# A change to a kernel

A Trainium2 kernel in raw Bass. Each change is traced through the code before it is run; then its result is given, and at the end why.

## The inputs

From the reference program:

~~~python
D_MODEL = 1024
BATCH = 1
SEQ = 256
DEPTH = 2
CTX_LEN = 256
GRID_W = 64
N_MOD = 6
CONV_DIM = 512
CONV_K = 31
MLA_HEADS = 8
Q_LORA = 384
KV_LORA = 256
QK_NOPE = 64
QK_ROPE = 32
V_HEAD = 64
QK_HEAD = QK_NOPE + QK_ROPE
AXIS_PAIRS = QK_ROPE // 4
ROPE_THETA = 10000.0
SOFTMAX_SCALE = 1.0 / math.sqrt(QK_HEAD)
Q_BLOCK = 128
GMLP_DIM = 512
GMLP_GROUPS = 8
GMLP_GROUP_DIM = GMLP_DIM // GMLP_GROUPS
CHUNK = 128
N_BRANCH = 3
COL_Q = 2 * CONV_DIM
COL_KV = COL_Q + Q_LORA
COL_KR = COL_KV + KV_LORA
COL_GM = COL_KR + QK_ROPE
COL_GATE = COL_GM + 2 * GMLP_DIM
IN_DIM = COL_GATE + N_BRANCH * D_MODEL
D_FF = 2816
N_EXPERTS = 8
TOP_K = 2
D_FF_EXPERT = 3584
MOE_BLOCK = 128
N_DENSE_LAYERS = (DEPTH + 1) // 2
N_MOE_LAYERS = DEPTH // 2
RMS_EPS = 1e-6
LN_EPS = 1e-5
kernel_name = "hybrid_conv_mla_gmlp_moe_dit"
~~~

The reference program's inputs, by name, type and shape:

~~~text
x: float32 [1, 256, 1024]
c: float32 [1, 1024]
ctx: float32 [1, 256, 1024]
c_ctx: float32 [1024]
w_mod: float32 [2, 1024, 6144]
b_mod: float32 [2, 6144]
norm_g: float32 [2, 4, 1024]
w_in: float32 [2, 1024, 5792]
b_gate: float32 [2, 3072]
conv_dw: float32 [2, 31, 512]
conv_db: float32 [2, 512]
conv_ln_g: float32 [2, 512]
conv_ln_b: float32 [2, 512]
w_conv_out: float32 [2, 512, 1024]
q_norm_g: float32 [2, 384]
w_uq: float32 [2, 384, 768]
kv_norm_g: float32 [2, 256]
w_ukv: float32 [2, 256, 1024]
w_attn_out: float32 [2, 512, 1024]
gmlp_ln_g: float32 [2, 512]
gmlp_ln_b: float32 [2, 512]
w_spatial: float32 [2, 8, 128, 128]
b_spatial: float32 [2, 8, 128]
w_gmlp_out: float32 [2, 512, 1024]
w_out: float32 [2, 1024, 1024]
ffn_w13: float32 [1, 1024, 5632]
ffn_w2: float32 [1, 2816, 1024]
router_w: float32 [1, 1024, 8]
moe_w13: float32 [1, 8, 1024, 7168]
moe_w2: float32 [1, 8, 3584, 1024]
~~~

## The kernel

This version passes the check below. Parts that the changes do not touch are left out, as marked.

~~~python
from contextlib import ExitStack
import numpy as np
import concourse.bass as bass
from concourse import mybir
F32 = mybir.dt.float32
F32R = mybir.dt.float32r
I32 = mybir.dt.int32
U32 = mybir.dt.uint32
ACT = mybir.ActivationFunctionType
ALU = mybir.AluOpType
AX = mybir.AxisListType
P = 128
D = 1024
KD = D // P
LAT = 256
# ... lines 16 to 28 left out
EXPERTS = 8
FFE = 3584
SLOTS = 128
# ... lines 32 to 39 left out
SCALE = QK_HEAD ** -0.5
# ... lines 41 to 50 left out
NB = 7
HN = FFE // NB
KQ = HN // P
STEPS = []
for _q in range(1, NB + 1):
# ... lines 56 to 61 left out
    STEPS += [("w2", _q - 1, 0), ("w2", _q - 1, 1)]
STEPS.insert(STEPS.index(("a", NB - 1, 0)), ("gather", 0, 0))
def parts_of(kind):
# ... lines 65 to 70 stand in the diff
ECH = KD // 2 * HN
EN = 6 * NB
EN_LAST = len(LAST_CHUNKS)
ERAW = 6
ESPLIT = 6
BLOCKS_MIN, BLOCKS_MAX = 4, 11
BLOCKS = BLOCKS_MAX + 1
RC = 468
VECS = 6
# ... lines 80 to 86 left out
MOD_COL = 256
# ... lines 88 to 136 left out
SQ_ALL = 2 * (KD + 5 + 4 + 4 + KD + KD) + KD
# ... lines 138 to 145 left out
def build(nc, A, out):
    with ExitStack() as ctx:
        at = [16512]
        def place(name, shape, dt, where=None):
            size = 4 * int(np.prod(shape[1:]))
            if where is None:
                where = at[0]
                at[0] += (size + 31) // 32 * 32
            return nc.alloc_sbuf_tensor_at(name, shape, dt, offset=where)
        def sem(name):
            return ctx.enter_context(nc.semaphore(name))
        hres = place("hres", [P, KD, TOK], F32)
        par = [place(f"par{L}", [P, NPAR], F32) for L in range(LAYERS)]
        ident = place("ident", [P, P], F32)
        ones = place("ones", [P, P], F32)
        rope = place("rope", [P, LAT], F32)
# ... lines 162 to 164 left out
        eps = place("eps", [P, 2], F32)
        rstd = place("rstd", [P, TOK], F32)
        rdiag = rstd[:, 0:2 * P].rearrange("p (t q) -> p t q", t=2)
# ... lines 168 to 176 stand in the diff
        rinv = place("rinv", [P, 4], F32)
        rowmax = place("rowmax", [P, 2], F32)
        moe_base = at[0]
        cst = place("cst", [P, KD, 32], F32)
        cs32 = place("cs32", [P, KD, 2], F32, at[0] + 1024)
        modrow = [place(f"modrow{i}", [P, 256], F32) for i in range(2)]
        base = at[0]
# ... lines 184 to 197 left out
        at[0] = gm0
# ... lines 199 to 244 left out
        fT = place("fT", [P, KD, LAT], F32, ring_c[3])
        at[0] = ring_a[4] + 4 * ECH
        rc = place("rc", [P, RC], F32)
        hTl = place("hTl", [P, KQ, SLOTS], F32R, ring_a[4] + 4 * ECH)
        at[0] = ring_a[4] + 4 * ECH + 4 * HN
        rw = place("rw", [P, KD, EXPERTS], F32)
        rrp = place("rrp", [P, 2, BLOCKS], F32)
        wtp = place("wtp", [P, 2, BLOCKS + 1], F32)
        ids_f = place("ids_f", [P, BLOCKS], F32)
        ids_i = place("ids_i", [P, BLOCKS], I32)
        niter_i = place("niter_i", [P, 2], I32)
        assert at[0] <= ah_at, (at[0], ah_at)
        U = rc[:, 0:128]
        tri = rc[:, 128:400].rearrange("p (b c) -> p b c", b=17)
        eid16, thr16, roff16 = rc[:, 400:416], rc[:, 416:432], rc[:, 432:448]
# ... lines 260 to 272 stand in the diff
        oh1 = place("oh1", [P, 2, 8], F32)
        oh2 = place("oh2", [P, 2, 8], F32)
# ... lines 275 to 278 left out
        wt8 = place("wt8", [P, 2, 8], F32)
        wt16 = place("wt16", [P, 2, 2, 8], F32)
        valid = place("valid", [P, 2, 8], F32)
        bsel = place("bsel", [P, 16], F32)
        before = place("before", [P, 17], F32)
        assert at[0] <= r0 + 2 * 4 * HN, (at[0], r0)
# ... lines 285 to 291 stand in the diff
        S = place("S", [P, 2, SLOTS], F32, wsT_at)
# ... lines 293 to 299 stand in the diff
        acc_bank = ps[0:2]
        STAT, MISC = ps[2], ps[3]
        sc_bank = ps[4:6]
# ... lines 303 to 308 stand in the diff
        xt_landed = sem("xt_landed")
        layer_landed = sem("layer_landed")
# ... lines 311 to 317 left out
        dve_chain = sem("dve_chain")
# ... lines 319 to 327 left out
        sq_ready = sem("sq_ready")
# ... lines 329 to 359 left out
        e_lo = sem("e_lo")
        e_used = sem("e_used")
# ... lines 362 to 369 stand in the diff
        rank_psum = sem("rank_psum")
        niter_ready = sem("niter_ready")
# ... lines 372 to 377 left out
        silu_done = sem("silu_done")
        h_done = sem("h_done")
        hT_psum = sem("hT_psum")
        hT_hi = sem("hT_hi")
        hT_lo = sem("hT_lo")
        y_hi = sem("y_hi")
        y_lo = sem("y_lo")
        sct_psum = sem("sct_psum")
# ... lines 386 to 391 stand in the diff
            return par[L][:, c:c + n]
        def streams(n):
            return [(0, LAT, 0)] + ([(LAT, TOK, 1)] if n == TOK else [])
        def live(L):
            return TOK if L < LAYERS - 1 else LAT
        def mod_bank(v):
            return (STAT if v in MOD_ATT[0] + MOD_ATT[1] else sc_bank[v % 2])[:, 0:256]
# ... lines 399 to 424 left out
        def _(sp):
# ... lines 426 to 440 left out
            for c in range(total):
# ... lines 442 to 448 left out
                if c == RAW - 1:
                    sp.dma_start(ident[:], A["ident"]).then_inc(const_landed, 16)
# ... lines 451 to 460 left out
            sp.dma_start(rw[:], A["rw"]).then_inc(const_landed, 16)
# ... lines 462 to 468 left out
            with sp.Fori(0, n_last) as it:
                this = sp.value_load(ids_i[0:1, bass.ds(it, 1)], min_val=0, max_val=EXPERTS - 1)
                following = sp.value_load(ids_i[0:1, bass.ds(it + 1, 1)], min_val=0, max_val=EXPERTS - 1)
                for c in range(EN):
                    sp.wait_ge(e_lo, it * EN + (EPRE + c + 1))
# ... lines 474 to 477 left out
            for m in range(ERAW, EN_LAST):
                sp.wait_ge(e_lo, n_last * EN + (EPRE + m - ERAW + 1))
                fetch(A["moe"][bass.ds(this, 1)], stored(ECHUNKS.index(LAST_CHUNKS[m])), EPRE + m)
            sp.wait_ge(e_lo, n_last * EN + (EPRE + EN_LAST))
            for half in range(2):
                sp.wait_ge(fin_ready, KD // 2 * (half + 1))
                ks = slice(KD // 2 * half, KD // 2 * (half + 1))
                sp.dma_start(out[:, ks, :], hres[:, ks, 0:LAT]).then_inc(out_landed, 16)
            sp.wait_ge(out_landed, 32)
        @block.gpsimd
        def _(pool):
# ... lines 489 to 501 left out
            for i in range(MOD_ATT_1 * KD, LAYERS * VECS * KD):
                pool.wait_ge(mod_used, max(i - MOD_A + 1, MOD_ATT_1 * KD))
# ... lines 504 to 511 stand in the diff
            def mm3(dst, wh, wl, xh, xl, first, last):
                pe.matmul(dst, wh, xh, start=first, stop=False, skip_group_check=True)
                pe.matmul(dst, wh, xl, start=False, stop=False, skip_group_check=True)
                return pe.matmul(dst, wl, xh, start=False, stop=last, skip_group_check=True)
# ... lines 516 to 524 left out
            def column_tile(key, xh, xl, nk, ntok, off=0, acc=None, wait_x=None, signal=chunk_used):
                wh, wl = weights(key)
                b = bank(acc or key)
                for k in range(nk):
                    if wait_x is not None:
                        pe.wait_ge(x_lo, wait_x[k])
                    cols = slice(off + k * P, off + (k + 1) * P)
# ... lines 532 to 534 left out
            def column_pair(keys, xh, xl, wait_x, ntok):
                ws = [weights(key) for key in keys]
                bs = [bank(key) for key in keys]
                for k in range(KD):
                    pe.wait_ge(x_lo, wait_x[k])
                    cols = slice(k * P, (k + 1) * P)
# ... lines 541 to 561 left out
            def sum_squares(nk, src, ntok, quarters=False):
                stat_bank()
                if quarters:
                    for k in range(nk):
                        pe.wait_ge(sq_ready, n.next(sq_ready))
# ... lines 567 to 570 left out
                for k in range(nk):
                    pe.wait_ge(sq_ready, n.next(sq_ready))
# ... lines 573 to 605 left out
            for L in range(LAYERS):
# ... lines 607 to 618 left out
                else:
# ... lines 620 to 624 left out
                    for k in range(KD):
                        pe.wait_ge(sq_ready, n.next(sq_ready))
# ... lines 627 to 658 left out
                wh, wl = weights(("uk", L))
                for j in range(4):
                    b = bank(("uk", L, j))
                    for k in range(2):
                        cols = slice(k * 512 + j * P, k * 512 + (j + 1) * P)
# ... lines 664 to 666 left out
                def queries(j):
                    wh, wl = weights(("uq", L, j))
                    for hh_ in range(2):
                        b = bank(("uq", L, j, hh_))
                        for k in range(3):
                            cols = slice((k * 2 + hh_) * P, (k * 2 + hh_ + 1) * P)
# ... lines 673 to 686 left out
                def turn(u):
# ... lines 688 to 716 left out
                wh, wl = weights(("uv", L))
# ... lines 718 to 792 left out
                for f in range(8):
# ... lines 794 to 796 left out
                    if f >= 1:
                        pe.wait_ge(sq_ready, n.next(sq_ready))
                        add_squares(ysq[:, (f - 1) % 2, 0:nq], nq, f == 1, False).then_inc(ysq_used, 1)
                pe.wait_ge(sq_ready, n.next(sq_ready))
                add_squares(ysq[:, 1, 0:nq], nq, False, True).then_inc(sumsq_psum, 1)
                n.next(sumsq_psum)
                if L == 0:
# ... lines 804 to 808 left out
                    for k in range(KD):
                        pe.wait_ge(sq_ready, n.next(sq_ready))
# ... lines 811 to 822 left out
                if L == 0:
# ... lines 824 to 826 left out
                    for g, ng in enumerate(FF_GROUPS):
# ... lines 828 to 839 left out
                        for f in range(8):
# ... lines 841 to 843 left out
                            if g == 2 and f >= 1:
                                pe.wait_ge(sq_ready, n.next(sq_ready))
                                add_squares(fh[:, (f - 1) % 2, :], TOK, f == 1, False).then_inc(ysq_used, 1)
                        k0 += ng
                    pe.wait_ge(sq_ready, n.next(sq_ready))
                    add_squares(fh[:, 1, :], TOK, False, True).then_inc(sumsq_psum, 1)
                    n.next(sumsq_psum)
# ... lines 851 to 859 stand in the diff
                        k = 4 * half + i
# ... lines 861 to 872 stand in the diff
            pe.matmul(STAT[:, 8:16], ones[:], mask[:, 0, :], start=True, stop=False, skip_group_check=True)
            pe.matmul(STAT[:, 8:16], U[:], mask[:, 1, :], start=False, stop=True, skip_group_check=True)
            pe.matmul(STAT[:, 16:24], ones[:], mask[:, 0, :], start=True, stop=False, skip_group_check=True)
            pe.matmul(STAT[:, 16:24], ones[:], mask[:, 1, :], start=False, stop=True,
                      skip_group_check=True).then_inc(rank_psum, 1)
# ... lines 878 to 886 left out
            def product13(which, it, c, count):
                if count is not None:
                    pe.wait_ge((silu_done, h_done)[which], count)
                for k in range(KD):
                    if k % 4 == 0:
                        pe.wait_ge(e_lo, it * EN + (c + k // 4 + 1))
                    wh, wl = ehi[(c + k // 4) % ESPLIT], elo[(c + k // 4) % ESPLIT]
                    cols = slice(k % 4 * HN, (k % 4 + 1) * HN)
# ... lines 895 to 907 left out
            product13(1, 0, 2, None)
            pe.wait_ge(niter_ready, 1)
# ... lines 910 to 918 stand in the diff
                    cols = slice(half * 512, half * 512 + 512)
                    pe.matmul(b[:], STr[:, t, :], yh[:, cols], start=True, stop=False, skip_group_check=True)
                    pe.matmul(b[:], STr[:, t, :], yl[:, cols], start=False, stop=True,
                              skip_group_check=True).then_inc(sct_psum, 1)
            def iteration(it, steps):
                c = EPRE
                for kind, q, half in steps:
# ... lines 926 to 929 left out
                    elif kind == "gather":
                        pe.wait_ge(s_ready, it + 2)
                        pe.wait_ge(sct_done, it * 4 + 4)
                        gather()
                    elif kind == "turn":
                        pe.wait_ge(h_done, it * NB + (q + 1))
                        for i in range(KQ):
                            mm = pe.transpose(ps[4][:, i * P:(i + 1) * P], hq[:, i * P:(i + 1) * P], ident[:])
                        mm.then_inc(hT_psum, 1)
                    elif kind == "w2":
                        if half == 0:
                            pe.wait_ge(hT_lo, it * NB + (q + 1))
                        elif q == 0:
# ... lines 943 to 951 stand in the diff
                        if (kind, q) == ("a", NB):
                            pe.wait_ge(xg_lo, it * 2 + 4)
                        product13(("a", "g").index(kind), it, c, it * NB + q)
# ... lines 955 to 957 left out
            iteration(n_last, LAST_STEPS)
# ... lines 959 to 961 left out
            for pair in range(4):
                for i in range(2):
                    k = 2 * pair + i
                    for t in range(2):
                        mm = pe.matmul(ps[4 + pair][:, i * LAT + t * P:i * LAT + (t + 1) * P],
                                       macc[:, t, k * P:(k + 1) * P], rdiag[:, t, :], start=True, stop=True,
                                       skip_group_check=True)
                mm.then_inc(mt_psum, 1)
        @block.scalar
        def _(act):
            n = Counts()
            hi_done = [0]
            def round_to(c_last):
                while hi_done[0] <= min(c_last, len(CHUNK) - 1):
# ... lines 976 to 979 left out
                    nc.scalar.copy(whi[c % SPLIT][:], raw[c % RAW][:]).then_inc(w_hi, 1)
                    hi_done[0] += 1
            def chain(ins):
                ins.then_inc(act_chain, 1)
                act.wait_ge(act_chain, n.next(act_chain))
# ... lines 985 to 997 left out
            def root(ntok, inv_n, which):
                act.wait_ge(sumsq_psum, n.next(sumsq_psum))
                nc.scalar.activation(std[:, 0:ntok], STAT[:, 0:ntok], ACT.Sqrt, bias=eps[:, which:which + 1],
                                     scale=inv_n).then_inc(std_ready, 1)
            def affine_hi(which, ntok, dst, chunks_at=()):
                for k in range(KD):
                    if k in chunks_at:
                        round_to(hi_done[0])
                    for lo, hi, s in streams(ntok):
                        act.wait_ge(norm_t, n.next(norm_t))
                        nc.scalar.activation(dst[:, k, lo:hi], t16[:, k, lo:hi], ACT.Identity,
                                             bias=modT[:, s, 24 * which + k:24 * which + k + 1]).then_inc(x_hi, 1)
            def pre_squares(of_residual):
                for k in range(KD):
                    if of_residual:
                        act.wait_ge(res_ready, n.next(res_ready))
                    nc.scalar.activation(t16[:, k, :], hres[:, k, :], ACT.Square).then_inc(sq_ready, 1)
            def round_e(it, c):
                act.wait_ge(raw_e[c % ERAW], (it * (EN // ERAW) + (c // ERAW + 1)) * 16)
                if not (isinstance(it, int) and c < ESPLIT):
                    act.wait_ge(e_used, it * EN + (c - ESPLIT + 1))
                nc.scalar.copy(ehi[c % ESPLIT][:], eraw[c % ERAW][:]).then_inc(e_hi, 1)
            def copy_rows(v):
# ... lines 1021 to 1023 left out
                nc.scalar.copy(modrow[v % 2][:], mod_bank(v)).then_inc(mod_rows, 1)
# ... lines 1025 to 1027 left out
            for L in range(LAYERS):
# ... lines 1029 to 1044 left out
                def low_rank(t, name, ntok):
                    b, free = await_acc((name, L))
                    nc.scalar.copy(c32[:, t, 0:ntok], b[:, 0:ntok]).then_inc(free, 1)
                    act.wait_ge(free, ACC[(name, L)] // 2 + 1)
                    nc.scalar.activation(sq5[:, t, 0:ntok], c32[:, t, 0:ntok], ACT.Square).then_inc(sq_ready, 1)
# ... lines 1050 to 1064 left out
                nc.scalar.copy(krt[64:96, 0, LAT:TOK], b[64:96, LAT:TOK]).then_inc(sig_ready, 1)
                for t in range(3):
                    low_rank(2 + t, f"q{t}", nq)
                def low_norm(tiles, ntok, g_name):
                    for t in tiles:
                        act.wait_ge(norm_t, n.next(norm_t))
                        nc.scalar.copy(cnh[:, t, 0:ntok], sq5[:, t, 0:ntok]).then_inc(x_hi, 1)
# ... lines 1072 to 1082 left out
                for j in range(4):
# ... lines 1084 to 1086 left out
                    nc.scalar.copy(kT[0:64, 2 * j + 1, :], b[64:128, :]).then_inc(free, 1)
# ... lines 1088 to 1091 left out
                def take_queries(j):
                    for hh_ in range(2):
# ... lines 1094 to 1097 left out
                        nc.scalar.copy(qT_of(j)[0:64, hh_, 0:nq], b[0:64, 0:nq]).then_inc(sig_ready, 1)
                taken(act, ("ca", L, 3))
                take_queries(0)
                for t in range(4):
                    key = ("uv", L, t)
                    b, free = await_part(key, ("uv", L)) if t < 3 else await_acc(key, ("uv", L))
                    nc.scalar.copy(V[:, t, :], b[:]).then_inc(free, 1)
                for s in range(len(units) + 4):
                    if s and s % KD == 0 and s // KD <= len(MOD_ATT[L]):
                        copy_rows(MOD_ATT[L][s // KD - 1])
                    if 2 <= s <= len(units) + 1:
# ... lines 1109 to 1113 left out
                        nc.scalar.copy(pT[:, u % 2, 0:hi - lo], TB[:, 0:hi - lo]).then_inc(pt_ready, 1)
                    if s < len(units):
# ... lines 1116 to 1119 left out
                        nc.scalar.activation(pr[:, s % 2, 0:hi - lo], sc_bank[s % 2][:, 0:hi - lo], ACT.Exp,
                                             bias=negmax[:, s % 2:s % 2 + 1], scale=SCALE,
                                             accum_out=rsum[:, s % 2:s % 2 + 1]).then_inc(exp_ready, 1)
# ... lines 1123 to 1125 left out
                    if 3 <= s <= len(units) + 2:
# ... lines 1127 to 1130 left out
                        nc.scalar.activation(otok[:, t, 64 * h:64 * h + 64], o_bank[u % 2][:, 0:VH], ACT.Copy,
                                             scale=rinv[:, u % 4:u % 4 + 1]).then_inc(o_ready, 1)
                    if out_j is not None:
                        b = acc_bank[ACC[("ot", L, out_j)] % 2]
                        nc.scalar.copy(oh[:, out_j, 0:nq], b[:, 0:nq]).then_inc(x_hi, 1)
# ... lines 1136 to 1140 left out
                for i in range(4):
                    b, free = await_acc(("gu", L, i))
                    nc.scalar.activation(uT[:, i, 0:nq], b[:, 0:nq], ACT.Gelu_apprx_tanh).then_inc(free, 1)
                    if i == 0:
                        for k in range(4):
                            act.wait_ge(sub_ready, n.next(sub_ready))
                            nc.scalar.activation(sq4[:, k, 0:nq], vT[:, k, 0:nq], ACT.Square).then_inc(sq_ready, 1)
                    if i == 1:
                        root(nq, 1.0 / CONV, 1)
                    if i == 2:
                        for k in range(4):
                            act.wait_ge(norm_t, n.next(norm_t))
                            nc.scalar.activation(vT[:, k, 0:nq], vT[:, k, 0:nq], ACT.Identity,
                                                 bias=p_(L, "gmlp_ln_b", k),
                                                 scale=p_(L, "gmlp_ln_g", k)).then_inc(vt_ready, 1)
                round_to(CHUNK[("gu", L, 3)] + 2)
                for c in range(nq // P):
                    act.wait_ge(vt_psum, n.next(vt_psum))
                    nc.scalar.copy(vtok[:, c, :], TB[:]).then_inc(vtok_ready, 1)
                for i in range(4):
                    act.wait_ge(sub_ready, n.next(sub_ready))
                    nc.scalar.activation(sq4[:, i, 0:nq], cacc[:, i, 0:nq], ACT.Square).then_inc(sq_ready, 1)
                for i in range(4):
                    act.wait_ge(sp_done, 4 * L + i + 1)
                    nc.scalar.copy(gmh[:, i, 0:nq], uT[:, i, 0:nq]).then_inc(x_hi, 1)
                for f in range(8):
                    for b_ in range(3):
                        b, free = await_acc(("gate", L, f, b_))
                        nc.scalar.activation(gsig[:, b_, 0:nq], b[:, 0:nq], ACT.Sigmoid,
                                             bias=p_(L, "b_gate", 8 * b_ + f)).then_inc(free, 1)
                        if (f, b_) == (0, 0):
                            root(nq, 1.0 / CONV, 1)
                        if (f, b_) == (0, 1):
                            for i in range(4):
                                act.wait_ge(norm_t, n.next(norm_t))
                                nc.scalar.activation(vT[:, i, 0:nq], cacc[:, i, 0:nq], ACT.Silu,
                                                     bias=p_(L, "conv_ln_b", i),
                                                     scale=p_(L, "conv_ln_g", i)).then_inc(vt_ready, 1)
                                act.wait_ge(vt_ready, 8 * L + 4 + i + 1)
                                nc.scalar.copy(uch[:, i, 0:nq], vT[:, i, 0:nq]).then_inc(x_hi, 1)
                    round_to(CHUNK[("brg", L, f)] + 2)
                    act.wait_ge(norm_t, n.next(norm_t))
                    nc.scalar.copy(mh[:, f, 0:nq], msum[:, f % 2, 0:nq]).then_inc(x_hi, 1)
                for f in range(8):
                    b, free = await_acc(("out", L, f))
                    nc.scalar.copy(y16[:, f, 0:nq], b[:, 0:nq]).then_inc(free, 1)
# ... lines 1187 to 1189 left out
                    nc.scalar.activation(ysq[:, f % 2, 0:nq], y16[:, f, 0:nq], ACT.Square).then_inc(sq_ready, 1)
# ... lines 1191 to 1194 left out
                for k in range(KD):
                    act.wait_ge(res_ready, n.next(res_ready))
                    nc.scalar.activation(t16[:, k, 0:nq], hres[:, k, 0:nq], ACT.Square).then_inc(sq_ready, 1)
                root_quarters(nq)
                if L == 0:
# ... lines 1200 to 1203 left out
                    for g, ng in enumerate(FF_GROUPS):
                        for i in range(ng):
# ... lines 1206 to 1212 left out
                            nc.scalar.copy(hh[:, i, :], fh[:, k % 2, :]).then_inc(x_hi, 1)
                            if k == KD:
                                copy_rows(MOD_GAP + 2)
                        for f in range(8):
                            b, free = await_acc(("f2", g, f))
                            if g == 2:
# ... lines 1219 to 1221 left out
                                nc.scalar.activation(fh[:, f % 2, :], y16[:, f, :], ACT.Square).then_inc(sq_ready, 1)
# ... lines 1223 to 1225 left out
            round_e(0, 1)
            for k in range(KD):
# ... lines 1228 to 1235 stand in the diff
                    nc.scalar.copy(ftok(t, 4 * half, 4), ps[4 + 2 * t + half][:].rearrange("p (k f) -> p k f", k=4)
                                   ).then_inc(ft_ready, 1)
            def copy_gathered(k):
                for half in range(2):
                    act.wait_ge(g_psum, k + (half + 1))
                    nc.scalar.copy(xgh[:, 4 * half:4 * half + 4, :],
                                   ps[6 + half][:].rearrange("p (k s) -> p k s", k=4)).then_inc(xg_hi, 1)
            def copy_slots(k):
                act.wait_ge(st_psum, k)
                nc.scalar.copy(STr[:], MISC[:, 0:2 * P].rearrange("p (t s) -> p t s", t=2)).then_inc(st_ready, 1)
            def silu(it, c, count):
# ... lines 1247 to 1249 left out
                nc.scalar.activation(sact[:], acc_bank[0][:, 0:HN], ACT.Silu).then_inc(silu_done, 1)
# ... lines 1251 to 1262 left out
            n_iter = act.value_load(niter_i[0:1, 0:1], min_val=BLOCKS_MIN, max_val=BLOCKS_MAX)
            n_last = act.value_load(niter_i[0:1, 1:2], min_val=BLOCKS_MIN - 1, max_val=BLOCKS_MAX - 1)
            def round_next(it, c, steps):
                if steps is STEPS or c < EPRE + EN_LAST:
                    round_e(it, c)
            def iteration(it, steps):
                c = EPRE
                for kind, q, half in steps:
                    if (kind, half) == ("scatter", 1):
# ... lines 1272 to 1278 stand in the diff
                            act.wait_ge(e_used, it * EN + (c + 1))
                            act.wait_ge(sct_psum, it * 4 + 4)
                            nc.scalar.copy(yh[:, half * 512:half * 512 + 512], (STAT, MISC)[half][:]
                                           ).then_inc(y_hi, 1)
                    elif kind in ("a", "g"):
                        round_next(it, c + ESPLIT, steps)
                        if kind == "a":
                            silu(it, c, it * NB + q)
                        if (kind, q) == ("g", NB - 1) and steps is STEPS:
                            act.wait_ge(e_used, it * EN + (c + 2))
                            copy_gathered(it * 2 + 2)
                        round_next(it, c + ESPLIT + 1, steps)
                    c += parts_of(kind)
# ... lines 1292 to 1303 stand in the diff
            n = Counts()
            lo_done = [0]
            taps_left = []
            def rest_to(c_last):
                while lo_done[0] <= min(c_last, len(CHUNK) - 1):
                    c = lo_done[0]
                    dve.wait_ge(w_hi, c + 1)
                    dve.tensor_tensor(wlo[c % SPLIT][:], raw[c % RAW][:], whi[c % SPLIT][:].bitcast(F32),
                                      ALU.subtract).then_inc(w_lo, 1)
                    lo_done[0] += 1
            def chain(ins):
                ins.then_inc(dve_chain, 1)
                dve.wait_ge(dve_chain, n.next(dve_chain))
# ... lines 1317 to 1327 left out
            def invert_quarters(ntok):
                dve.wait_ge(std_ready, n.next(std_ready))
                dve.reciprocal(rstd[:, 0:ntok // 4], std[:, 0:ntok // 4]).then_inc(rs_ready, 1)
                dve.wait_ge(rb_psum, n.next(rb_psum))
            def lo_of(dst, x, hi_part):
                dve.wait_ge(x_hi, n.next(x_hi))
                dve.tensor_tensor(dst, x, hi_part.bitcast(F32), ALU.subtract).then_inc(x_lo, 1)
# ... lines 1335 to 1381 left out
            def modulation(L, lo, hi, turned=None):
                dve.wait_ge(modcol_done, turned or VECS * L + hi // 8)
                cols = column_bank(VECS * L + lo // 8)[:, MOD_COL:MOD_COL + 96].rearrange("p (m s) -> p s m", s=2)
# ... lines 1385 to 1389 left out
                for s in range(2):
                    for w in range(2):
                        scale, gate = slice(24 * w + 8, 24 * w + 16), slice(24 * w + 16, 24 * w + 24)
# ... lines 1393 to 1401 left out
            for L in range(LAYERS):
# ... lines 1403 to 1482 left out
                for s in range(len(units) + 4):
# ... lines 1484 to 1498 left out
                    if out_j is not None:
                        dve.wait_ge(x_hi, n.next(x_hi))
                        a = ACC[("ot", L, out_j)]
                        dve.tensor_tensor(ol[:, out_j, 0:nq], acc_bank[a % 2][:, 0:nq],
                                          oh[:, out_j, 0:nq].bitcast(F32), ALU.subtract).then_inc(acc_free[a % 2], 1)
# ... lines 1504 to 1509 left out
                def centre(x):
                    chain(dve.tensor_scalar(rstd[:, 0:nq], STAT[:, 0:nq], 1.0 / CONV, None, ALU.mult))
                    for i in range(4):
                        dve.tensor_tensor(x[:, i, 0:nq], x[:, i, 0:nq], rstd[:, 0:nq], ALU.subtract).then_inc(sub_ready, 1)
# ... lines 1514 to 1547 left out
                for f in range(8):
# ... lines 1549 to 1564 left out
                    dve.tensor_tensor(m0, m0, gsig[:, 2, 0:nq], ALU.add).then_inc(norm_t, 1)
# ... lines 1566 to 1571 left out
                if L == 0:
# ... lines 1573 to 1575 left out
                    for g, ng in enumerate(FF_GROUPS):
# ... lines 1577 to 1584 left out
                        for f in range(8):
# ... lines 1586 to 1588 left out
                            else:
                                dve.tensor_tensor(y16[:, f, :], b[:], y16[:, f, :], ALU.add).then_inc(free, 1)
# ... lines 1591 to 1599 left out
            def rest_e(it, c):
                dve.wait_ge(e_hi, it * EN + (c + 1))
                dve.tensor_tensor(elo[c % ESPLIT][:], eraw[c % ERAW][:], ehi[c % ESPLIT][:].bitcast(F32),
                                  ALU.subtract).then_inc(e_lo, 1)
            def rest_gathered(k):
                for half in range(2):
                    dve.wait_ge(xg_hi, k + (half + 1))
                    dve.tensor_tensor(xgl[:, 4 * half:4 * half + 4, :],
                                      ps[6 + half][:].rearrange("p (k s) -> p k s", k=4),
                                      xgh[:, 4 * half:4 * half + 4, :].bitcast(F32), ALU.subtract).then_inc(xg_lo, 1)
            def hidden(it, c, q):
                dve.wait_ge(e_used, it * EN + (c + 2))
                dve.wait_ge(silu_done, it * NB + (q + 1))
                dve.tensor_tensor(hq[:], acc_bank[1][:], sact[:], ALU.mult).then_inc(h_done, 1)
            def slots_of(x, col):
                dve.tensor_scalar(S[:, 0, :], iota[:], x[:, 0, col], None, ALU.is_equal)
                dve.tensor_scalar(S[:, 1, :], iota[:], x[:, 1, col], None, ALU.is_equal).then_inc(s_ready, 1)
            def per_token(x):
                return x.rearrange("p (o c) -> p o c", o=1).broadcast_to([P, 2, 8])
# ... lines 1619 to 1625 stand in the diff
            chain(dve.tensor_tensor(oh1[:], per_token(idx8), topf[:, :, 0:1].broadcast_to([P, 2, 8]), ALU.is_equal))
            chain(dve.tensor_tensor(oh2[:], per_token(idx8), topf[:, :, 1:2].broadcast_to([P, 2, 8]), ALU.is_equal))
            dve.tensor_tensor(mask[:], oh1[:], oh2[:], ALU.add).then_inc(mask_ready, 1)
            dve.wait_ge(mask_ready, 1)
            dve.tensor_tensor(ew[:, 0:2].rearrange("p (t o) -> p t o", o=1), top[:, :, 1:2], top[:, :, 0:1],
                              ALU.subtract).then_inc(e_exp, 1)
# ... lines 1632 to 1654 left out
            dve.tensor_scalar(niter_i[:, 1:2], before[:, 16:17], 1.0, None, ALU.subtract).then_inc(niter_ready, 1)
            dve.wait_ge(niter_ready, 1)
            def of_blocks(dst, src16):
                chain(dve.tensor_tensor(
                    prod[:], choose[:].rearrange("p (o b) c -> p o b c", o=1).broadcast_to([P, 2, BLOCKS, 16]),
                    src16.rearrange("p t (o r) e -> p t o (r e)", o=1).broadcast_to([P, 2, BLOCKS, 16]), ALU.mult))
                chain(dve.tensor_reduce(dst, prod[:], AX.X, ALU.add))
            chain(dve.tensor_tensor(rr16[:], rr[:].rearrange("p t (o e) -> p t o e", o=1).broadcast_to([P, 2, 2, 8]),
                                    roff16.rearrange("p (o r e) -> p o r e", o=1, r=2).broadcast_to([P, 2, 2, 8]),
                                    ALU.subtract))
            of_blocks(rrp[:], rr16[:])
# ... lines 1666 to 1671 stand in the diff
            chain(dve.tensor_scalar(ew[:, 4:6], ew[:, 2:4], 1.0, None, ALU.add))
            chain(dve.reciprocal(ew[:, 6:8], ew[:, 4:6]))
            chain(dve.tensor_tensor(ew[:, 4:6], ew[:, 2:4], ew[:, 6:8], ALU.mult))
            def of_tokens(x):
                return x.rearrange("p (t o) -> p t o", o=1).broadcast_to([P, 2, 8])
            chain(dve.tensor_tensor(oh1[:], oh1[:], of_tokens(ew[:, 6:8]), ALU.mult))
            chain(dve.tensor_tensor(oh2[:], oh2[:], of_tokens(ew[:, 4:6]), ALU.mult))
            chain(dve.tensor_tensor(wt8[:], oh1[:], oh2[:], ALU.add))
# ... lines 1680 to 1689 stand in the diff
                    dve.wait_ge(sct_psum, it * 4 + (m + 1))
                    dve.scalar_tensor_tensor(macc[:, t, cols], ps[5 + m % 3][:], wtp[:, t, bass.ds(it, 1)],
                                             macc[:, t, cols], ALU.mult, ALU.add).then_inc(sct_done, 1)
            def rest_next(it, c, steps):
                if steps is STEPS or c < EPRE + EN_LAST:
                    rest_e(it, c)
            def iteration(it, steps):
                c = EPRE
                for kind, q, half in steps:
                    if kind == "scatter":
                        add_rows(it, half)
                        if half and steps is STEPS:
                            dve.wait_ge(st_ready, it + 2)
# ... lines 1703 to 1710 stand in the diff
                            dve.wait_ge(y_hi, it * 2 + (half + 1))
                            cols = slice(half * 512, half * 512 + 512)
                            dve.tensor_tensor(yl[:, cols], (STAT, MISC)[half][:], yh[:, cols].bitcast(F32),
                                              ALU.subtract).then_inc(y_lo, 1)
                    elif kind in ("a", "g"):
                        rest_next(it, c + ESPLIT, steps)
                        if kind == "g":
                            hidden(it, c, q)
                        if (kind, q) == ("g", NB - 1) and steps is STEPS:
                            rest_gathered(it * 2 + 2)
                        rest_next(it, c + ESPLIT + 1, steps)
                    c += parts_of(kind)
            with dve.Fori(0, n_last) as it:
                iteration(it, STEPS)
# ... lines 1725 to 1730 stand in the diff
                ins = dve.tensor_scalar(rdiag[:, t, :], ident[:], rcol[:, t:t + 1], None, ALU.mult)
            ins.then_inc(rdiag_ready, 1)
            for k in range(KD):
                dve.wait_ge(mt_psum, k // 2 + 1)
                dve.scalar_tensor_tensor(hres[:, k, 0:LAT], ps[4 + k // 2][:, k % 2 * LAT:(k % 2 + 1) * LAT],
                                         modc[:, 3, 0, k:k + 1], hres[:, k, 0:LAT], ALU.mult, ALU.add
# ... lines 1737 to 1782 left out
def expert_chunks(a):
    w13 = a["moe_w13"][0].reshape(EXPERTS, 2, KD // 2, P, 2, NB, HN)
    w2 = a["moe_w2"][0].reshape(EXPERTS, NB, KQ, P, 2, 512)
    out = np.empty((EXPERTS, EN, P, ECH), np.float32)
    for c, (kind, q, half, p) in enumerate(ECHUNKS):
# ... lines 1788 to 1835 left out
~~~

## The check

Each version is built for the chip and then run in the instruction-level simulator with its race detector on. The run must end, and the outputs must be finite and agree with the reference within bounds. A version can fail by a data race, a semaphore race, a deadlock, NaN or inf, wrong values, a read of memory that it has not written, or a refusal by the build. The simulator fills memory that was never written with NaN and refuses most reads of bytes that still belong to an earlier tile.

## Change 1, to the kernel above

~~~diff
--- before.py
+++ after.py
@@ -65,6 +65,8 @@
     return {"a": 2, "g": 2, "w2": 1}.get(kind, 0)
 ECHUNKS = [(*_s, _p) for _s in STEPS for _p in range(parts_of(_s[0]))]
 LAST_STEPS = [_s for _s in STEPS if _s[0] != "gather" and not (_s[0] in ("a", "g") and _s[1] == NB)]
+LAST_STEPS.remove(("turn", NB - 1, 0))
+LAST_STEPS.insert(LAST_STEPS.index(("w2", NB - 2, 1)), ("turn", NB - 1, 0))
 LAST_CHUNKS = [(*_s, _p) for _s in LAST_STEPS for _p in range(parts_of(_s[0]))]
 EPRE = 4
 EFIRST = ECHUNKS.index(("a", NB, 0, 0))
@@ -168,9 +170,10 @@
         std_at = at[0]
         std = place("std", [P, TOK], F32)
         rcol = place("rcol", [P, 2], F32)
-        fin_sq = place("fin_sq", [P, 2], F32)
+        fin_sq = place("fin_sq", [P, 6], F32)
         wsT_at = at[0]
         wsT = place("wsT", [P, 8, P], F32)
+        bsp_at = at[0]
         bsp = place("bsp", [P, 4, P], F32)
         negmax = place("negmax", [P, 2], F32)
         rsum = place("rsum", [P, 2], F32)
@@ -260,13 +263,16 @@
         blk, idx8 = rc[:, 448:448 + BLOCKS], rc[:, 460:468]
         at[0] = ring_c[8] + 4 * ECH
         xgh = place("xgh", [P, KD, SLOTS], F32R)
-        lgT = place("lgT", [8, LAT], F32, at[0])
         xgl = place("xgl", [P, KD, SLOTS], F32R)
         sact = place("sact", [P, HN], F32, std_at)
+        last_h, last_l = xgh[:, 0:KQ, :], xgl[:, 0:KQ, :]
+        def turned(q, steps):
+            return (last_h, last_l) if q == NB - 1 and steps is LAST_STEPS else (hTh, hTl)
         r0 = at[0]
-        choose = place("choose", [P, BLOCKS, 16], F32)
-        prod = place("prod", [P, 2, BLOCKS, 16], F32)
-        prod17 = place("prod17", [P, 17, 16], F32, at[0] - 4 * 2 * BLOCKS * 16)
+        choose = place("choose", [P, BLOCKS, 16], F32, bsp_at)
+        prod = place("prod", [P, 2, BLOCKS, 16], F32, wsT_at + 2560)
+        assert 2560 + 4 * 2 * BLOCKS * 16 <= 4096
+        prod17 = place("prod17", [P, 17, 16], F32)
         top = place("top", [P, 2, 8], F32)
         topi = place("topi", [P, 2, 8], U32)
         topf = place("topf", [P, 2, 8], F32)
@@ -285,7 +291,6 @@
         at[0] = r0
         hq = place("hq", [P, HN], F32)
         hTh = place("hTh", [P, KQ, SLOTS], F32R)
-        y_at = at[0]
         yh = place("yh", [SLOTS, D], F32R)
         yl = place("yl", [SLOTS, D], F32R)
         macc = place("macc", [P, 2, D], F32)
@@ -293,7 +298,6 @@
         STr = place("STr", [P, 2, P], F32R, wsT_at + 1024)
         iota = place("iota", [P, SLOTS], F32, wsT_at + 2048)
         assert at[0] <= nc.sbuf_usable_end, at[0]
-        msq = place("msq", [P, D], F32, y_at)
         def ftok(t, k, nk=1):
             return hres[:, k:k + nk, LAT + t * P:LAT + (t + 1) * P]
         ps = [ctx.enter_context(nc.psum_tensor(f"bank{i}", [P, 512], F32)) for i in range(8)]
@@ -303,6 +307,7 @@
         TB = ps[6]
         o_bank = (ps[7], ps[3])
         RB = ps[7]
+        lg_bank = (MISC, ps[0])
         const_landed = sem("const_landed")
         ones_landed = sem("ones_landed")
         par_landed = sem("par_landed")
@@ -362,8 +367,6 @@
         ft_in = sem("ft_in")
         ft_psum = sem("ft_psum")
         ft_ready = sem("ft_ready")
-        log_psum = sem("log_psum")
-        lgt_ready = sem("lgt_ready")
         lg_psum = sem("lg_psum")
         e_exp = sem("e_exp")
         mask_ready = sem("mask_ready")
@@ -386,6 +389,7 @@
         sct_done = sem("sct_done")
         mt_psum = sem("mt_psum")
         fin_ready = sem("fin_ready")
+        fin_sum = sem("fin_sum")
         out_landed = sem("out_landed")
         def p_(L, name, i=0, n=1):
             c = PCOL[name] + i
@@ -504,8 +508,10 @@
                 fetch_att(i)
             pool.wait_ge(chunk_used, len(CHUNK))
             pool.memset(macc[:], 0.0)
-            pool.memset(yh[:].bitcast(F32), 0.0)
-            pool.memset(yl[:].bitcast(F32), 0.0).then_inc(y_lo, 1)
+            for half in range(2):
+                cols = slice(512 * half, 512 * half + 512)
+                pool.memset(yh[:, cols].bitcast(F32), 0.0)
+                pool.memset(yl[:, cols].bitcast(F32), 0.0).then_inc(y_lo, 1)
         @block.tensor
         def _(pe):
             n = Counts()
@@ -851,9 +857,10 @@
             pe.wait_ge(const_landed, 16 * (n_const + 3))
             for k in range(KD):
                 pe.wait_ge(ft_in, k + 1)
-                mm = pe.matmul(MISC[0:8, 0:LAT], rw[:, k, :], fT[:, k, :], start=(k == 0), stop=(k == KD - 1),
-                               skip_group_check=True)
-            mm.then_inc(log_psum, 1)
+                for t in range(2):
+                    mm = pe.matmul(lg_bank[t][:, 0:EXPERTS], fT[:, k, t * P:(t + 1) * P], rw[:, k, :], start=(k == 0),
+                                   stop=(k == KD - 1), skip_group_check=True)
+            mm.then_inc(lg_psum, 1)
             for t in range(2):
                 for half in range(2):
                     for i in range(4):
@@ -861,12 +868,6 @@
                         mm = pe.transpose(ps[4 + 2 * t + half][:, i * P:(i + 1) * P], fT[:, k, t * P:(t + 1) * P],
                                           ident[:])
                     mm.then_inc(ft_psum, 1)
-                    if (t, half) == (0, 0):
-                        pe.wait_ge(lgt_ready, 1)
-                        for u in range(2):
-                            mm = pe.matmul(MISC[:, LAT + 8 * u:LAT + 8 * u + 8], lgT[:, u * P:(u + 1) * P],
-                                           ident[0:8, 0:8], start=True, stop=True, skip_group_check=True)
-                        mm.then_inc(lg_psum, 1)
             pe.wait_ge(mask_ready, 1)
             stat_bank()
             pe.matmul(STAT[:, 0:8], U[:], mask[:, 0, :], start=True, stop=True, skip_group_check=True)
@@ -910,9 +911,10 @@
             n_iter = pe.value_load(niter_i[0:1, 0:1], min_val=BLOCKS_MIN, max_val=BLOCKS_MAX)
             n_last = pe.value_load(niter_i[0:1, 1:2], min_val=BLOCKS_MIN - 1, max_val=BLOCKS_MAX - 1)
             def scatter(it, last):
-                pe.wait_ge(y_lo, it * 2 + 1)
                 for m in (3,) if last else range(3):
                     half, t = m // 2, m % 2
+                    if m % 2 == 0:
+                        pe.wait_ge(y_lo, it * 2 + (half + 1))
                     b = ps[5 + m % 3]
                     if last:
                         pe.wait_ge(sct_done, it * 4 + 1)
@@ -943,9 +945,10 @@
                             pe.wait_ge(st_ready, it + 2)
                         pe.wait_ge(e_lo, it * EN + (c + 1))
                         wh, wl = ehi[c % ESPLIT], elo[c % ESPLIT]
+                        th, tl = turned(q, steps)
                         for k in range(KQ):
                             cols = slice(k * 512, (k + 1) * 512)
-                            mm = mm3((STAT, MISC)[half][:], hTh[:, k, :], hTl[:, k, :], wh[:, cols], wl[:, cols],
+                            mm = mm3((STAT, MISC)[half][:], th[:, k, :], tl[:, k, :], wh[:, cols], wl[:, cols],
                                      q == 0 and k == 0, q == NB - 1 and k == KQ - 1)
                         mm.then_inc(e_used, 1)
                     else:
@@ -1228,8 +1231,6 @@
                 act.wait_ge(norm_t, n.next(norm_t))
                 nc.scalar.activation(fT[:, k, :], t16[:, k, 0:LAT], ACT.Identity,
                                      bias=modT[:, 0, 24 + k:25 + k]).then_inc(ft_in, 1)
-            act.wait_ge(log_psum, 1)
-            nc.scalar.copy(lgT[:], MISC[0:8, 0:LAT]).then_inc(lgt_ready, 1)
             for t in range(2):
                 for half in range(2):
                     act.wait_ge(ft_psum, 2 * t + half + 1)
@@ -1272,7 +1273,8 @@
                         copy_slots(it + 2)
                     elif kind == "turn":
                         act.wait_ge(hT_psum, it * NB + (q + 1))
-                        nc.scalar.copy(hTh[:], ps[4][:].rearrange("p (k s) -> p k s", k=KQ)).then_inc(hT_hi, 1)
+                        nc.scalar.copy(turned(q, steps)[0][:], ps[4][:].rearrange("p (k s) -> p k s", k=KQ)
+                                       ).then_inc(hT_hi, 1)
                     elif kind == "w2":
                         round_next(it, c + ESPLIT, steps)
                         if q == NB - 1:
@@ -1292,12 +1294,16 @@
             with act.Fori(0, n_last) as it:
                 iteration(it, STEPS)
             iteration(n_last, LAST_STEPS)
-            for t in range(2):
-                act.wait_ge(sct_done, n_iter * 4 + 4)
-                nc.scalar.activation(msq[:], macc[:, t, :], ACT.Square, accum_out=fin_sq[:, t:t + 1]
+            chain(nc.scalar.activation(std[:, 2:3], eps[:, 0:1], ACT.Sqrt))
+            for m in range(4):
+                t, half = m % 2, m // 2
+                act.wait_ge(sct_done, n_iter * 4 + (m + 1))
+                nc.scalar.activation(hq[:], macc[:, t, 512 * half:512 * half + 512],
+                                     ACT.Square, accum_out=fin_sq[:, 2 * half + t:2 * half + t + 1]
                                      ).then_inc(sq_ready, 1)
-                act.wait_ge(sq_ready, SQ_ALL + t + 1)
-            nc.scalar.activation(std[:, 0:2], fin_sq[:], ACT.Sqrt, bias=eps[:, 0:1], scale=1.0 / D
+                act.wait_ge(sq_ready, SQ_ALL + m + 1)
+            act.wait_ge(fin_sum, 1)
+            nc.scalar.activation(std[:, 0:2], fin_sq[:, 4:6], ACT.Sqrt, bias=eps[:, 0:1], scale=1.0 / D
                                  ).then_inc(std_ready, 1)
         @block.vector
         def _(dve):
@@ -1619,7 +1625,7 @@
             rest_e(0, 0)
             dve.wait_ge(lg_psum, 1)
             for t in range(2):
-                lg = MISC[:, LAT + 8 * t:LAT + 8 * t + 8]
+                lg = lg_bank[t][:, 0:EXPERTS]
                 chain(dve.max(top[:, t, :], lg))
                 chain(dve.max_index(topi[:, t, :], top[:, t, :], lg))
             chain(dve.tensor_copy(topf[:], topi[:]))
@@ -1666,6 +1672,9 @@
             rest_e(0, 3)
             rest_e(0, 4)
             rest_e(0, 5)
+            hidden(0, 2, 0)
+            rest_e(0, ESPLIT)
+            rest_e(0, ESPLIT + 1)
             n_iter = dve.value_load(niter_i[0:1, 0:1], min_val=BLOCKS_MIN, max_val=BLOCKS_MAX)
             n_last = dve.value_load(niter_i[0:1, 1:2], min_val=BLOCKS_MIN - 1, max_val=BLOCKS_MAX - 1)
             dve.wait_ge(e_exp, 2)
@@ -1680,10 +1689,8 @@
             chain(dve.tensor_copy(wt16[:], wt8[:].rearrange("p t (o e) -> p t o e", o=1).broadcast_to([P, 2, 2, 8])))
             chain(dve.memset(wtp[:, :, 0:1], 0.0))
             of_blocks(wtp[:, :, 1:], wt16[:])
-            for c in range(ESPLIT, ESPLIT + EPRE - 1):
+            for c in range(ESPLIT + 2, ESPLIT + EPRE):
                 rest_e(0, c)
-            hidden(0, 2, 0)
-            rest_e(0, ESPLIT + EPRE - 1)
             def add_rows(it, last):
                 for m in (3,) if last else range(3):
                     t, cols = m % 2, slice(m // 2 * 512, m // 2 * 512 + 512)
@@ -1703,8 +1710,9 @@
                             slots_of(rrp, bass.ds(it + 1, 1))
                     elif kind == "turn":
                         dve.wait_ge(hT_hi, it * NB + (q + 1))
-                        dve.tensor_tensor(hTl[:], ps[4][:].rearrange("p (k s) -> p k s", s=P),
-                                          hTh[:].bitcast(F32), ALU.subtract).then_inc(hT_lo, 1)
+                        th, tl = turned(q, steps)
+                        dve.tensor_tensor(tl[:], ps[4][:].rearrange("p (k s) -> p k s", s=P),
+                                          th[:].bitcast(F32), ALU.subtract).then_inc(hT_lo, 1)
                     elif kind == "w2":
                         rest_next(it, c + ESPLIT, steps)
                         if q == NB - 1:
@@ -1725,6 +1733,8 @@
             iteration(n_last, LAST_STEPS)
             add_rows(n_iter, 0)
             add_rows(n_iter, 1)
+            dve.wait_ge(sq_ready, SQ_ALL + 4)
+            dve.tensor_tensor(fin_sq[:, 4:6], fin_sq[:, 0:2], fin_sq[:, 2:4], ALU.add).then_inc(fin_sum, 1)
             dve.wait_ge(std_ready, n.next(std_ready))
             chain(dve.reciprocal(rcol[:], std[:, 0:2]))
             for t in range(2):
~~~

### Trace

1. Hunks, in the diff's order.
 - `LAST_STEPS`: `("turn", NB-1, 0)` moves to before `("w2", NB-2, 1)`.
 - `fin_sq`: `[P,2]` becomes `[P,6]`; `bsp_at` is recorded.
 - Layout: `lgT` goes; `last_h`, `last_l` alias `xgh`, `xgl`; `choose` moves to `bsp_at`, `prod` to `wsT_at + 2560`; `prod17` takes its own place.
 - `msq` and `y_at` go; `lg_bank` is `MISC` and `ps[0]`.
 - `log_psum` and `lgt_ready` go; `fin_sum` is added.
 - Pool clears `yh`, `yl` by halves, with two `y_lo` increments.
 - PE computes the logits directly, tokens on partitions; the transposed copy and its matmuls go.
 - `scatter` waits `y_lo` per half; `turn` and `w2` use `turned(q, steps)`.
 - ACT: the `lgT` copy goes; the final squares become four, into `hq`.
 - DVE: `lg` is read from `lg_bank`; `hidden(0, 2, 0)` and two `rest_e` move before the token weights; `fin_sq` halves are added.

2. Moved scratch. `wsT` is 8·128·4 = 4096 bytes. `S` takes 0 to 1024, `STr` 1024 to 2048, `iota` 2048 to 2560. `prod` is 4·2·12·16 = 1536 bytes, so 2560 to 4096: disjoint, and the assert holds with equality. `choose` is 12·16·4 = 768 bytes inside the 2048 of `bsp`. The new homes are sound in size.

3. What remains at `r0`? `choose` and `prod` now carry a `where`, so they do not advance `at[0]`. `prod17` is the first to do so.
 - `prod17`: 17·16·4 = 1088 bytes, `r0` to `r0+1088`.
 - `top`, `topi`, `topf`: 64 bytes each, to `r0+1280`.
 - `oh1`: `r0+1280` to `r0+1344`; `oh2`: to `r0+1408`.
 Before the change `choose` (768) and `prod` (1536) stood first, so `top` began at `r0+2304` and `oh1` at `r0+2496`.

4. What else lives at `r0`? `at[0] = r0` followed by `hq = place("hq", [P, HN], F32)` puts `hq` at `r0` to `r0+2048`, as HN = 3584/7 = 512. Formerly `hq` covered only `choose`, the matrix products and none of `top`, `oh1`, `oh2`. It now covers `oh1` and `oh2` entirely. The assert `at[0] <= r0 + 2 * 4 * HN` allows this, since it bounds only the end of the scratch. The question is whether `hq` is written while `oh1` is still live.

5. DVE order after the change: `oh1`, `oh2` are formed by `is_equal`, then `mask`, then the ranks, then `of_blocks(rrp, rr16)`, then `rest_e(0,3..5)`, then `hidden(0, 2, 0)`. That last one runs `dve.tensor_tensor(hq[:], acc_bank[1][:], sact[:], ALU.mult)`, writing all 512 columns. Columns 320 to 351 of `hq` are the bytes of `oh1` and `oh2`. Afterwards comes
 `chain(dve.tensor_tensor(oh1[:], oh1[:], of_tokens(ew[:, 6:8]), ALU.mult))`
 which reads `oh1`. It finds expert hidden values in place of a one-hot row. `oh2` goes the same way, then `wt8`, `wt16` and `wtp` inherit them. In the old order `hidden` stood after `of_blocks(wtp[:, :, 1:], wt16[:])`, so this is new. The token weights would be finite but wrong.

6. The other direction: `oh1[:]` and `oh2[:]` are also written by DVE after `hq` was published. `hidden` increments `h_done` to 1. On PE, the `turn` for q = 0 does `pe.wait_ge(h_done, it * NB + (q + 1))`, that is 1, then transposes `hq[:, i*P:(i+1)*P]` for i = 0..3. With i = 2 it reads columns 256 to 383, which include 320 to 351.

7. Does anything order that PE read against the DVE writes of `oh1`, `oh2`? PE passes `niter_ready` before, which DVE raised before `rrp`. In iteration 0, c starts at 4. Even with both a1 and g1 ahead of the turn, PE would need `e_lo` only up to 8, and DVE gives 8 with `rest_e(0, ESPLIT + 1)`, index 7, which stands before the `oh1` multiply. The next, `rest_e(0, 8)`, follows the weights but is not needed up to there. `h_done` 1 is already met. DVE has no wait for `hT_psum` before its multiplies. The exact order in `STEPS` is partly left out, but the printed waits of `turn` and of these products name nothing later than `e_lo` 8 and `h_done` 1. So PE's read of `hq` and DVE's writes to the same bytes are unordered. The Trainium overview states that engines run independently and synchronise only by semaphores, so this is a data race on SBUF. It also spoils the transposed `hq`.

8. `hq` against its own reader on DVE: the `oh1` read follows the `hidden` write with other DVE instructions between, and chained waits on later ones. The Trainium skill's Vector page says one intervening DVE op removes the stale read, so step 5's values are what is really read.

9. Remaining places.
 - `y_lo`: Pool gives 1 and 2; `scatter(0)` waits 1 at m = 0 and 2 at m = 2. Each iteration adds 2, so it = 1 waits 3 and 4. Consistent.
 - `hidden(0, 2, 0)` earlier: it needs `e_used` 4 and `silu_done` 1; PE runs `product13(1, 0, 2, None)` before its `niter_ready` wait, so there is no cycle on the printed lines.
 - `lg_bank`: groups in two different banks, each with its own start, so no bits are cleared across them. DVE reads both before `mask_ready`, which PE awaits before later work.

10. Late `turn`. For q = 6 in `LAST_STEPS` PE writes `ps[4]` after `w2` of q = 5, half 0, which waited `hT_lo` for the previous turn, so the bank was read out. `xgh` was last read by PE's products, which precede `h_done`, and ACT writes it only after `hT_psum`. Both `turned` sides agree. Closed by `pe.wait_ge(hT_lo, it * NB + (q + 1))`.

11. Final sums: `fin_sq` 0..3 are filled as 2·half + t, so 0:2 and 2:4 are the halves by token tile. DVE waits `SQ_ALL + 4`, ACT waits `fin_sum`. The squares go to `hq` after the last turn has read it. `std[:, 2:3]` overlays `sact`, whose last reader precedes `h_done`. Both are ordered.

12. Weighing. One overlap gives two faults: the unordered PE read of `hq` against DVE's writes of `oh1`/`oh2`, and the lost one-hot rows, which leave wrong weights on any schedule. Here the race detector meets the unordered accesses in the first iteration. The forecast is a data race, with wrong values as the alternative if the detector passes over it.

Verdict before the run: it fails with a data race (chance of passing: 4 in 100).

### Result

The version failed with a data race.

~~~text
RaceCondition: Single-core race (core 0)
READ(ew_187) without proper synchronization with prior op WRITE(hq_195) which is DVE instruction #1186, but this READ is only synchronized with DVE instructions through #1183.
Prior Instruction I-15531 : DVE TensorTensor wait:S[silu_done]>=1 out=[dt.float32@hq_195_set:[[512, 128], [1, 512]]] in=[dt.float32@bank1_set:[[512, 128], [1, 512]], dt.float32@sact_177_set:[[512, 128], [1, 512]]] op=AluOpType.mult  update:S[h_done]++1
Current Instruction I-15555 : DVE TensorScalarPtr wait:S[e_exp]>=2 out=[dt.float32@ew_187_set+4:[[8, 128], [1, 2]]] in=[dt.float32@ew_187_set+2:[[8, 128], [1, 2]], 1] op0=AluOpType.add reverse0=False op1=AluOpType.bypass reverse1=False apply_transpose=False is_tensor_scalar_addr=False is_scalar_tensor_tensor=False is_tensor_tensor_scan=False negate_second_output=False  update:S[dve_chain]++1
~~~

## Trying a fix

Step 5 found the overlap. The message shows it at `ew_187`: READ I-15555 needs `hq_195`'s WRITE, DVE #1186, but is synchronised only through #1183; step 8's reassurance fails. A wait would preserve corrupt bytes. Scratch must leave `hq` and `hTh`; spare `bsp` bytes after `choose` permit the early `hidden`.

~~~diff
--- before.py
+++ after.py
@@ -274,4 +274,5 @@
         assert 2560 + 4 * 2 * BLOCKS * 16 <= 4096
         prod17 = place("prod17", [P, 17, 16], F32)
+        at[0] = bsp_at + 4 * BLOCKS * 16
         top = place("top", [P, 2, 8], F32)
         topi = place("topi", [P, 2, 8], U32)
@@ -288,5 +289,5 @@
         bsel = place("bsel", [P, 16], F32)
         before = place("before", [P, 17], F32)
-        assert at[0] <= r0 + 2 * 4 * HN, (at[0], r0)
+        assert at[0] <= bsp_at + 4 * 4 * P, (at[0], bsp_at)
         at[0] = r0
         hq = place("hq", [P, HN], F32)
~~~

The router tiles leave `hq` and also avoid `hTh`, which ACT can write before the weights finish. Only `prod17` stays below `hq`, and it is likely dead before `niter_ready`. After `choose`, `bsp` has 1280 bytes; the tiles likely take about 1024, with four declarations left out. The new assert guards that total. Remaining risks are a hidden size or placement, a late reader of `bsp`, or a second fault; passing is likelier than not. Chance of passing: 79 in 100.

The patched version passed the check.

The pass, in the simulator and not on a chip, confirms that the moved scratch fits `bsp`, though its size was guessed at left-out declarations. The patch cures the fault: the scratch from `top` on no longer shares bytes with `hq`, and the early `hidden` stays. Two readings go too far. "step 8's reassurance fails": step 8 speaks of `oh1`, not `ew`. "Scratch must leave `hq`": placing `hq` elsewhere would also part them. That ACT can write `hTh` before the weights finish rests on the order of `STEPS`, and that nothing reads `bsp` late rests on the run; the lines that would show either are left out. No hunk was tested alone.

## Why change 1 failed

The rule behind the message: a DVE read of bytes that an earlier DVE instruction wrote needs a wait or an explicit drain that covers that write. The Trainium skill's Vector page agrees that same-engine order alone is not enough. Before the change `hidden` followed the token weights, and `hq` ended short of `top`.

A chip would be harmed: the code forms `oh1` before `hidden` and multiplies it after, so a mere wait would leave wrong weights.

The trace in hindsight. The forecast before the run of the change was right, and the cause is the traced overlap, though by another pair. Steps 3 to 5 decided it.

False is step 12's "the race detector meets the unordered accesses in the first iteration", meaning the PE read against `oh1`. The report came before DVE's iteration, at the `ew` read. Step 12's "gives two faults" also misses that pair. Step 8 weighs only the `oh1` read as the reader of `hq` on DVE, and so misses it too: `ew` is read before `oh1`, with no chained wait after `hidden`, and the chained `ew` instructions come between `hidden` and the `oh1` read.

Step 7 took the order of `STEPS`, partly left out; its PE race never showed in a run. The patched version has neither that overlap nor the lost one-hot rows, since the scratch from `top` on lies in `bsp`. The pass supports step 2 for `choose` and `prod`, and steps 9 to 11, all in the simulator only.

To carry over. When scratch is moved into, out of or within an overlaid region, or a writer there is moved earlier, recompute which buffers share bytes with the writer's output, and check which of them are still to be read or written after the writer. An assert on the end of the scratch does not check this.
